# A change to a kernel

A Trainium2 kernel in raw Bass. Each change is traced through the code before it is run; then its result is given, and at the end why.

## The inputs

From the reference program:

~~~python
D_MODEL = 1024
BATCH = 1
SEQ = 1024
DEPTH = 2
DEC_BATCH = 8
DEC_SEQ = 16
PAST_LEN = 256
CHUNK = 64
QBLOCK = 128
RMS_EPS = 1e-6
NEG_BIG = -1e30
RWKV_HEADS = 8
RWKV_HEAD_DIM = 64
RWKV_WIDTH = RWKV_HEADS * RWKV_HEAD_DIM
DECAY_LORA = 64
AAA_LORA = 64
RWKV_SHIFT_WIDTH = 3 * RWKV_WIDTH + DECAY_LORA + AAA_LORA
GN_EPS = 64e-5
MLA_HEADS = 8
MLA_NOPE = 64
MLA_ROPE = 32
MLA_V = 64
MLA_Q_LORA = 384
MLA_KV_LORA = 256
MLA_WIDTH = MLA_HEADS * MLA_V
ROPE_THETA = 10000.0
SB_HEADS = 8
SB_HEAD_DIM = 64
SB_WIDTH = SB_HEADS * SB_HEAD_DIM
N_BRANCH = 3
IN_SIZES = (RWKV_SHIFT_WIDTH, RWKV_WIDTH, MLA_Q_LORA, MLA_KV_LORA, MLA_ROPE, MLA_WIDTH,
            SB_WIDTH, SB_WIDTH, SB_WIDTH, SB_WIDTH, N_BRANCH * D_MODEL)
D_IN = (RWKV_SHIFT_WIDTH + RWKV_WIDTH + MLA_Q_LORA + MLA_KV_LORA + MLA_ROPE + MLA_WIDTH
        + 4 * SB_WIDTH + N_BRANCH * D_MODEL)
RWKV_SIZES = (RWKV_WIDTH, RWKV_WIDTH, RWKV_WIDTH, DECAY_LORA, AAA_LORA)
~~~

The reference program's inputs, by name, type and shape:

~~~text
x_prompt: float32 [1, 1024, 1024]
x_sample: float32 [8, 16, 1024]
state_rwkv_wkv: float32 [2, 8, 8, 64, 64]
state_rwkv_shift: float32 [2, 8, 1, 1664]
cache_mla_ckv: float32 [2, 8, 256, 256]
cache_mla_krope: float32 [2, 8, 256, 32]
cache_sb_k: float32 [2, 8, 256, 8, 64]
cache_sb_v: float32 [2, 8, 256, 8, 64]
c_prompt: float32 [1, 1024]
c_sample: float32 [8, 1024]
w_ada: float32 [2, 1024, 3072]
b_ada: float32 [2, 3072]
norm_g: float32 [2, 1024]
w_in: float32 [2, 1024, 8480]
rwkv_mu: float32 [2, 1664]
rwkv_w0: float32 [2, 512]
rwkv_w_up: float32 [2, 64, 512]
rwkv_a0: float32 [2, 512]
rwkv_a_up: float32 [2, 64, 512]
rwkv_k_k: float32 [2, 512]
rwkv_k_a: float32 [2, 512]
rwkv_r_k: float32 [2, 512]
rwkv_gn_g: float32 [2, 512]
rwkv_gn_b: float32 [2, 512]
w_br_rwkv: float32 [2, 512, 1024]
mla_q_norm: float32 [2, 384]
mla_w_uq: float32 [2, 384, 768]
mla_kv_norm: float32 [2, 256]
mla_w_ukv: float32 [2, 256, 1024]
mla_qn_nope: float32 [2, 64]
mla_qn_rope: float32 [2, 32]
mla_kn_nope: float32 [2, 64]
mla_kn_rope: float32 [2, 32]
w_br_mla: float32 [2, 512, 1024]
w_br_sb: float32 [2, 512, 1024]
w_out: float32 [2, 1024, 1024]
~~~

## The kernel

This version passes the check below. Parts that the changes do not touch are left out, as marked.

~~~python
from contextlib import ExitStack, contextmanager
from dataclasses import dataclass
import numpy as np
import concourse.bass as bass
from concourse import mybir
ALU = mybir.AluOpType
ACT = mybir.ActivationFunctionType
AX = mybir.AxisListType
F32 = mybir.dt.float32
P = 128
D = 1024
KD = D // P
L = 2
TP = 1024
NB = 8
TS = 16
PAST = 256
T = TP + NB * TS
NT = T // P
NPT = TP // P
# ... lines 21 to 23 left out
RW = 1664
W0 = 512
QL, KVL, RP = 384, 256, 32
QK = 96
# ... lines 28 to 80 left out
class InOrder:
    def __init__(self, eng, own):
        self.eng, self.own, self.n = eng, own, {}
    def __call__(self, ins, sem=None):
        sem = self.own if sem is None else sem
        self.n[sem.num] = self.n.get(sem.num, 0) + 1
        ins.then_inc(sem, 1)
# ... lines 88 to 102 left out
            def sb(name, shape, dt=F32):
                return ctx.enter_context(nc.sbuf_tensor(f"{name}_{self.k}", shape, dt))
# ... lines 105 to 110 left out
def build(nc, A, O, only=None):
# ... lines 112 to 114 left out
        S = Stages(nc)
        ps = ctx.enter_context(nc.psum_tensor("banks", [P, 8, 512], F32))
# ... lines 117 to 146 left out
def modulation(nc, S, A, l, ps, con, gates, x_state, hT):
    ident = con("ident")
    V, ACTE = nc.vector, nc.scalar
    NC, NG = 1 + NB, 3 * D // 512
    x_prompt, x_sample, x_copied = x_state
    names = ("c_loaded", "b_loaded", "gates_stored", "w0_loaded", "w1_loaded", "x0_loaded", "x1_loaded", "x2_loaded", "tanh_done", "silu_done", "cT_ready", "cT_copied",
             "mod_ready", "mod_added", "modT_ready", "modT_copied", "rows_ready", "rows_copied", "roots_done", "rstd_done", "xn_done",
             "x_turned", "turned_copied", "vec", "act_own")
    with S.stage(*names) as (block, sb, (c_loaded, b_loaded, gates_stored, w0_loaded, w1_loaded, x0_loaded, x1_loaded, x2_loaded, tanh_done, silu_done, cT_ready, cT_copied,
                                         mod_ready, mod_added, modT_ready, modT_copied, rows_ready, rows_copied, roots_done, rstd_done, xn_done,
                                         x_turned, turned_copied, vec, act_own)):
        w_loaded, x_loaded = (w0_loaded, w1_loaded), (x0_loaded, x1_loaded, x2_loaded)
        mod = sb("mod", [NC, 3 * D])
        X = sb("x_rows", [P, NT, D])
# ... lines 161 to 171 left out
        def _(sp):
# ... lines 173 to 183 left out
            for q in range(3):
                sp.dma_start(X[:, 3 * q:min(3 * q + 3, NPT), :], x_prompt[:, 3 * q:min(3 * q + 3, NPT), :]).then_inc(x_loaded[q], 16)
            sp.dma_start(X[:, NPT, :], x_sample).then_inc(x_loaded[2], 16)
# ... lines 187 to 192 left out
        def _(act):
            own = InOrder(act, act_own)
            act.wait_ge(c_loaded, 16)
            ACTE.activation(th[:, :], c[:, :], ACT.Tanh, scale=0.5).then_inc(tanh_done, 1)
            for q in range(3):
                act.wait_ge(x_loaded[q], 32 if q == 2 else 16)
                for i in range(3 * q, 3 * q + 3):
                    own(ACTE.activation(junk[:, :], X[:, i, :], ACT.Square, accum_out=ss[:, i:i + 1]))
                ACTE.activation(ss[:, 3 * q:3 * q + 3], ss[:, 3 * q:3 * q + 3], ACT.Sqrt, scale=1.0 / D, bias=con("eps")[:, 0:1]).then_inc(roots_done, 1)
                act.wait_ge(rstd_done, q + 1)
                for i in range(3 * q, 3 * q + 3):
                    if i >= 2:
                        act.wait_ge(x_turned, i - 1)
                    ACTE.activation(xn[i % 2][:, :], X[:, i, :], ACT.Copy, scale=ss[:, i:i + 1]).then_inc(xn_done, 1)
# ... lines 207 to 248 left out
        def _(dve):
            own = InOrder(dve, vec)
# ... lines 251 to 287 left out
def project(nc, pe, ps, banks, w, hT, ready, free, first, waits=None):
# ... lines 289 to 303 left out
def rwkv(nc, S, A, O, l, ps, con, hT, yg, zg):
    ident = con("ident")
    with ExitStack() as ctx:
# ... lines 307 to 309 left out
        R = RwkvTiles(
            RW=[keep(f"a_r_and_w{i}", [P, NT, 6, 64]) for i in range(2)], WS=keep("w_sample", [P, P]), BK=keep("b_swapped_and_k", [P, 2, T]), vT=keep("v_transposed", [P, T]),
            bonus=[keep(f"bonus{i}", [P, T]) for i in range(2)], zs=[keep(f"silu_z{i}", [P, T]) for i in range(2)],
            pend=[keep(f"decay_of_chunk{i}", [P, TP // 64 + NB]) for i in range(2)], par=[keep(f"parameters{i}", [P, 14]) for i in range(2)],
            TM=keep("bk_and_vu_rows", [P, NT, 4, P]), SI=keep("scores_r", [P, NPT, 2, P]), SS=keep("scores_r_sample", [P, 2, 2 * P]),
            Z=keep("z_solved", [P, NT, P]), kT=keep("k_shifted", [P, T]), w=[keep(f"w_piece{i}", [P, KD, P]) for i in range(2)],
            wl=keep("w_lora", [P, P]), sh=keep("shift_in", [P, 3, NB]), S0=keep("sample_states", [P, NB * 64]), lora=lora)
        names = ("loaded", "projected", "evacuated", "shifted", "stored", "first_loaded", "vec")
        with S.stage(*names) as (block, sb, (loaded, projected, evacuated, shifted, stored, first_loaded, vec)):
# ... lines 319 to 323 left out
            def _(sp):
# ... lines 325 to 327 left out
                count = load_first(sp, A, l, con, R, None, 0, first_loaded)
# ... lines 329 to 332 left out
                sp.wait_ge(first_loaded, count)
# ... lines 334 to 338 left out
            def _(act):
                for g in range(NTG):
                    act.wait_ge(projected, g + 1)
                    for a, s, b in pad_parts(g):
                        src = ps[:, g, a]
                        if s is None:
                            ins = nc.scalar.activation(pad[:, b], src, ACT.Copy)
                        else:
                            ins = nc.scalar.activation(seqs(pad[:, b])[:, :, 1:], src.rearrange("p (b t) -> p b t", t=TS), ACT.Copy)
                        ins.then_inc(evacuated, 1)
# ... lines 349 to 351 left out
            def _(dve):
                own = InOrder(dve, vec)
# ... lines 354 to 365 left out
class RwkvTiles:
# ... lines 367 to 377 left out
    Z: object
# ... lines 379 to 407 left out
    return rw[:, i, first:first + 2, :].rearrange("p s n -> p (s n)")
def token_shift(nc, own, pad, d, mu, out):
    cur = [pad[:, 1:1 + TP], seqs(pad[:, 1 + TP:PADW])[:, :, 1:]]
    prev = [pad[:, 0:TP], seqs(pad[:, 1 + TP:PADW])[:, :, 0:TS]]
    dd = [d[:, 0:TP], d[:, TP:T].rearrange("p (b t) -> p b t", t=TS)]
    oo = [out[:, 0:TP], out[:, TP:T].rearrange("p (b t) -> p b t", t=TS)]
    for i in range(2):
        own(nc.vector.tensor_tensor(dd[i], prev[i], cur[i], ALU.subtract))
    for i in range(2):
        own(nc.vector.scalar_tensor_tensor(oo[i], dd[i], mu, cur[i], ALU.mult, ALU.add))
HALVES = (slice(0, 64), slice(64, P))
def rwkv_solve(nc, S, A, l, ps, con, T_, h, nx):
    ident = con("ident")
    V, mm = nc.vector, nc.tensor.matmul
# ... lines 422 to 441 stand in the diff
        def step_bank(i):
            return 4 + 2 * (i % 2)
        def akv_bank(i, r):
            return 3
        def step(i, r, a, n):
            return ps[HALVES[r], step_bank(i), a:a + n]
        def inv(i, r, k, a, n):
            return ps[HALVES[r], step_bank(i) + 1, 2 * P * (k % 2) + a:2 * P * (k % 2) + a + n]
        out = inv
        def read_parts(i):
            return ((slice(0, P), step_bank(i)),)
        def akv_parts(i):
            return ((slice(0, P), 3),)
        def inv_parts(i, k):
            return ((slice(0, P), ps[:, step_bank(i) + 1, 2 * P * (k % 2):2 * P * (k % 2) + P]),)
        def out_parts(i, k):
            return ((slice(0, P), ps[:, step_bank(i) + 1, 2 * P * (k % 2):2 * P * (k % 2) + 2 * P]),)
        def by_head(ap):
            return ap.rearrange("p (h n) -> p h n", h=2)
        @block.tensor
        def _(pe):
            def scores(i):
                if not 0 <= i < NT:
                    return
                if i >= 1:
                    pe.wait_ge(masked, i)
                    pe.wait_ge(scores_read, i)
                for q in range(2):
                    for r in range(2):
                        tok = slice(P * i + 64 * r, P * i + 64 * r + 64)
                        a = 1 - r if q == 1 and i < NPT else r
                        for hh, hc in enumerate(HALVES):
                            mm(ps[HALVES[r], hh, P * q:P * q + P].rearrange("p (s n) -> p s n", s=2), BK[hc, q, tok], RW[hc, i, a:a + 4:3, :], start=True, stop=True)
                for r in range(2):
                    tok = slice(P * i + 64 * r, P * i + 64 * r + 64)
                    for hh, hc in enumerate(HALVES):
                        last = mm(ps[HALVES[r], hh, 2 * P:2 * P + 64], RW[hc, i, r, :], BK[hc, 0, tok], start=True, stop=True)
                last.then_inc(scores_ready, 1)
            def rows(i):
# ... lines 481 to 484 left out
                tile, turn = slice(P * i, P * i + P), nc.tensor.transpose
                first, second = slice(P * i, P * i + 64), slice(P * i + 64, P * i + P)
                turn(ps[:, 3, 0:P], rows_of(RW, i, 0), ident)
                turn(ps[:, 3, 3 * P:4 * P], vT[:, tile], ident)
                if i == NPT:
                    turn(ps[:, 3, P:2 * P], BK[:, 0, tile], ident)
                    last = turn(ps[:, 3, 2 * P:3 * P], BK[:, 1, tile], ident)
# ... lines 492 to 497 left out
            def akv(i):
# ... lines 499 to 502 left out
                for hh, hc in enumerate(HALVES):
                    for c, cc in enumerate(HALVES):
                        r = 1 - c if i < NPT else c
                        last = mm(ps[HALVES[r], akv_bank(i, r), 64 * hh:64 * hh + 64], KA[i % 2][cc, hh, :], TM[cc, i, 2, hc], start=True, stop=True)
                last.then_inc(akv_ready, 1)
            def power(i, n):
                for hh in range(2):
                    for r, rc in enumerate(HALVES):
                        m, mt = PW[n][i % 2][rc, hh, 0:64], PW[n][i % 2][rc, hh, 64:P]
                        if n < 2:
                            mm(step(i, r, P * hh, 64), mt, m, start=True, stop=True)
                        else:
                            last = mm(step(i, r, 64 * hh, 64), mt, m, start=True, stop=True)
                    for r, rc in enumerate(HALVES):
                        m, mt = PW[n][i % 2][rc, hh, 0:64], PW[n][i % 2][rc, hh, 64:P]
                        if n < 2:
                            last = mm(step(i, r, P * hh + 64, 64), m, mt, start=True, stop=True)
                last.then_inc(power_ready, 1)
            def inverse(i, k):
                for hh in range(2):
                    for r, rc in enumerate(HALVES):
                        p = P8[rc, hh, :] if k == 2 else PW[k + 1][i % 2][rc, hh, 0:64]
                        last = mm(inv(i, r, k, 64 * hh, 64), p, ET[i % 2][rc, hh, :], start=True, stop=True)
                last.then_inc(e_ready, 1)
            def turn(i, k):
                if not 0 <= i < NT:
                    return
                if k == 0:
                    pe.wait_ge(masked, i + 1)
                    if i >= 2:
                        pe.wait_ge(w_copied, i - 1)
                    power(i, 0)
                elif k <= 2:
                    pe.wait_ge(power_copied, 3 * i + k)
                    power(i, k)
                    if k == 2:
                        pe.wait_ge(e_added, 3 * i + 1)
                    inverse(i, k - 1)
                elif k == 3:
                    pe.wait_ge(power_copied, 3 * i + 3)
                    pe.wait_ge(e_added, 3 * i + 2)
                    inverse(i, 2)
                elif k == 4:
                    pe.wait_ge(e_added, 3 * i + 3)
                    pe.wait_ge(akv_copied, i + 1)
                    for hh in range(2):
# ... lines 549 to 568 stand in the diff
                    pe.wait_ge(xg_copied, i + 1)
                    nc.tensor.transpose(ps[:, step_bank(i), 0:P], WP[i % 2][:, :], ident).then_inc(w_ready, 1)
            scores(0)
            rows(0)
            for i in range(NT + 1):
                turn(i, 0)
                turn(i - 1, 5)
                scores(i + 1)
                turn(i, 1)
# ... lines 578 to 584 stand in the diff
                turn(i, 4)
        @block.scalar
        def _(act):
            copy = nc.scalar.activation
            def rows(i):
                if not 0 <= i < NT:
                    return
                act.wait_ge(rows_ready, i + 1)
                copy(RH[i % 2][:, :, 0:64], by_head(ps[:, 3, 0:P]), ACT.Copy)
                if i < NPT:
                    copy(TM[64:P, i, 3, :], ps[64:P, 3, 3 * P:4 * P], ACT.Copy)
                copy(TM[:, i, 0:3, :].rearrange("p q n -> p (q n)"), ps[:, 3, P:4 * P], ACT.Copy).then_inc(rows_copied, 1)
            def power(i, n):
                if not 0 <= i < NT:
                    return
                act.wait_ge(power_ready, 3 * i + n + 1)
                dst, w = (PW[n + 1][0], 2 * P) if n < 2 else (P8, P)
                for rc, bank in read_parts(i):
                    last = copy(dst[rc, :, :].rearrange("p h n -> p (h n)"), ps[rc, bank, 0:w], ACT.Copy)
                last.then_inc(power_copied, 1)
            def akv(i):
                if not 0 <= i < NT:
                    return
                act.wait_ge(akv_ready, i + 1)
                for rc, bank in akv_parts(i):
                    last = copy(RH[i % 2][rc, :, 64:P], by_head(ps[rc, bank, 0:P]), ACT.Copy)
                last.then_inc(akv_copied, 1)
            def x_and_g(i):
# ... lines 613 to 622 stand in the diff
                act.wait_ge(w_ready, i + 1)
                if i == NPT:
                    copy(WS[:, :], ps[:, step_bank(i), 0:P], ACT.Copy).then_inc(w_copied, 1)
                else:
                    copy(RW[:, i, 2:6:3, :], ps[:, step_bank(i), 0:P].rearrange("p (s n) -> p s n", s=2), ACT.Copy).then_inc(w_copied, 1)
# ... lines 628 to 633 stand in the diff
                w(i - 1)
                x_and_g(i)
                rows(i + 1)
        @block.vector
        def _(dve):
            own = InOrder(dve, vec)
            def bc(name):
                return con(name).unsqueeze(1).broadcast_to([P, 2, 64])
            def mask(i, k):
                if not 0 <= i < NT:
                    return
                s, low = i % 2, ps[:, 0:2, 2 * P:2 * P + 64]
                if k == 0:
                    dve.wait_ge(scores_ready, i + 1)
# ... lines 648 to 650 left out
                elif k == 1:
                    for r, rc in enumerate(HALVES):
                        src = ps[rc, 0:2, 0:2 * P].rearrange("p h (q s n) -> p h q s n", q=2, s=2)[:, :, :, 1, :]
                        if i == NPT:
                            dst = SS[rc, :, :].rearrange("p h (q n) -> p h q n", q=2)[:, :, :, 64 * r:64 * r + 64]
                        else:
                            dst = SI[rc, i, :, :].rearrange("p h (q n) -> p h q n", q=2)
                            if r == 0:
                                dst = dst[:, :, ::-1, :]
                        tri = con("tri16" if i == NPT else "tri64")[rc].unsqueeze(1).unsqueeze(1).broadcast_to([64, 2, 2, 64])
                        last = V.tensor_tensor(dst, src, tri, ALU.mult)
                    last.then_inc(scores_read, 1)
                elif k == 2:
# ... lines 664 to 666 left out
                elif k == 3:
                    if i == NPT:
                        return
                    if i >= 2:
                        dve.wait_ge(xg_ready, i - 1)
                    V.tensor_tensor(LO[s][:, :, :], low, bc("below16"), ALU.mult)
                else:
                    if i >= 2:
                        dve.wait_ge(xg_ready, i - 1)
                    own(V.tensor_tensor(PW[0][s][:, :, 64:P], ps[:, 0:2, 0:64], bc("up16"), ALU.mult))
                    own(V.tensor_tensor(ET[s][:, :, :], PW[0][s][:, :, 64:P], bc("ident64"), ALU.add), masked)
            def inverse(i, k):
                if not 0 <= i < NT:
                    return
                dve.wait_ge(e_ready, 3 * i + k + 1)
                for rc, e in inv_parts(i, k):
                    ins = V.tensor_tensor(ET[i % 2][rc, :, :], ET[i % 2][rc, :, :], by_head(e), ALU.add)
                own(ins, e_added)
            def solved(i, k):
                if not 0 <= i < NT:
# ... lines 687 to 703 stand in the diff
                        ins = V.tensor_tensor(Q[rc, :, :], g[rc, :, :], by_head(q), ALU.add)
                    own(ins, q_added)
            for k in (0, 2, 3, 4, 1):
                mask(0, k)
            for i in range(NT + 1):
# ... lines 709 to 719 stand in the diff
FILL = [(kind, g) for kind in ("lw", "la", "k", "r", "ss", "v", "bs", "z") for g in range(NTG)]
FILL_AT = {u: n for n, u in enumerate(FILL)}
FILL_SIZE = [KD if kind in "zkrv" else 1 for kind, g in FILL]
FILL_LEAD, FILL_MID, FILL_END = 24, 1, 4
NCK = TP // 64
Y_GROUPS = ((NPT, NT), (0, 3), (3, 6), (6, NPT))
def fill_chunk(n):
    end = sum(FILL_SIZE[:n + 1]) - FILL_LEAD
    return -1 if end <= 0 else min(NCK, -(-end // (FILL_MID + FILL_END)) - 1)
GATE_FILL = [("g", n) for n in range(2 * NTG)]
GATE_LEAD, GATE_MID, GATE_END = 18, 1, 1
def gate_chunk(n):
    end = KD * (n + 1) - GATE_LEAD
    return -1 if end <= 0 else min(NCK, -(-end // (GATE_MID + GATE_END)) - 1)
def rwkv_fused(nc, S, A, O, l, ps, con, hT, yg, zg, R, h, nx):
    ident = con("ident")
    V, ACTE = nc.vector, nc.scalar
    MU, W0C, A0, KK, KA, RK, GG, GB, OMU, OKA = 0, 3, 4, 5, 6, 7, 8, 9, 10, 13
    scan, prep = h is not None, nx is not None
    names = ("w0_loaded", "w1_loaded", "par_done", "fill_ready", "free0", "free1", "summed", "exps_done",
             "z_sigmoid", "shifted", "squared", "maxed", "rooted", "prod_done", "r_done", "k_stored", "rv_stored",
             "state_out", "u_ready", "u_added", "y_ready", "y_copied", "s_ready", "s_scaled",
             "stat_in", "stat_out", "y_normed", "y_turned", "y_gated", "y_stored", "z_gated", "sd_made", "g_sigmoid", "g_made", "g_stored", "vec", "act_own")
    with S.stage(*names) as (block, sb, (w0_loaded, w1_loaded, par_done, fill_ready, free0, free1, summed, exps_done,
                                         z_sigmoid, shifted, squared, maxed, rooted, prod_done, r_done, k_stored, rv_stored,
                                         state_out, u_ready, u_added, y_ready, y_copied, s_ready, s_scaled,
                                         stat_in, stat_out, y_normed, y_turned, y_gated, y_stored, z_gated, sd_made, g_sigmoid, g_made, g_stored, vec, act_own)):
# ... lines 747 to 762 left out
        if scan:
            RW, TM, SI, SS, Z = R.RW[h % 2], R.TM, R.SI, R.SS, R.Z
            Y = Z
            ST = sb("state", [P, P])
            S0 = R.S0
            SN = R.S0
            SD = sb("state_decayed", [P, P])
# ... lines 770 to 819 left out
        def _(pool):
            G = nc.gpsimd
            if scan:
                pool.wait_ge(z_sigmoid, 1)
                G.tensor_tensor(R.zs[h % 2][:, :], R.zs[h % 2][:, :], t[2][:, :], ALU.mult).then_inc(z_gated, 1)
            for n in range(NCK):
                if scan and n + 1 < NCK:
                    pool.wait_ge(s_scaled, n + 3)
                    G.tensor_tensor(SD[:, :], ST[:, :], R.pend[h % 2][:, n + 1:n + 2].broadcast_to([P, P]), ALU.mult).then_inc(sd_made, 1)
                if prep and n == 12:
# ... lines 830 to 832 left out
                    G.tensor_tensor(R.bonus[nx % 2][:, :], rT[:, :], vT[:, :], ALU.mult)
        @block.tensor
        def _(pe):
            mm = nc.tensor.matmul
            place = [0, 0]
            def fill(count):
                while count > 0 and place[0] < len(fills):
# ... lines 840 to 842 left out
                    if k == 0:
                        if n >= 2 and prep:
                            pe.wait_ge(free[n % 2], n // 2)
                        elif n >= 2:
# ... lines 847 to 857 left out
                    elif kind == "la":
                        last = mm(dst, wl[64:P, :], R.lora[64:P, c], start=True, stop=True)
                    elif kind in ("ss", "bs"):
                        last = mm(dst, con("blockones"), t[2][:, c], start=True, stop=True)
                    elif kind == "g":
# ... lines 863 to 873 left out
            def turns(q, bank, at=0):
                for x, i in enumerate(range(*Y_GROUPS[q])):
# ... lines 876 to 928 left out
        def _(act):
            own = InOrder(act, act_own)
            def evacuate(n):
# ... lines 932 to 941 left out
                elif kind == "la":
                    ACTE.activation(aT[:, c], src, ACT.Sigmoid, bias=par[:, A0:A0 + 1]).then_inc(free[n % 2], 1)
                elif kind == "z":
                    ACTE.activation(R.zs[nx % 2][:, c], src, ACT.Copy).then_inc(free[n % 2], 1)
                elif kind == "bs":
                    if g == 0:
                        act.wait_ge(r_done, 1)
                    ACTE.activation(rT[:, c], src, ACT.Copy).then_inc(free[n % 2], 1)
                else:
                    j = mu_of[kind]
                    mu = par[:, MU + j:MU + j + 1]
                    if g == 0:
# ... lines 954 to 957 left out
                        ACTE.activation(seqs(um[:, 1 + TP:PADW])[:, :, 0], sh[:, j, :], ACT.Copy, scale=mu)
                    for a, s, b in pad_parts(g):
                        if s is None:
                            ACTE.activation(um[:, b], ps[:, n % 2, a], ACT.Copy, scale=mu)
                        else:
                            ACTE.activation(seqs(um[:, b])[:, :, 1:], ps[:, n % 2, a].rearrange("p (b t) -> p b t", t=TS), ACT.Copy, scale=mu)
                    ACTE.activation(raw_of[kind][:, c], src, ACT.Copy).then_inc(free[n % 2], 1)
# ... lines 965 to 967 left out
            for n in range(-1, NCK + 1):
# ... lines 969 to 996 left out
                if scan and n % 2 == 1 and 0 <= n < NCK:
# ... lines 998 to 1000 left out
                    ACTE.activation(Y[0:64, i, :], ps[0:64, ub, 0:P], ACT.Copy)
                    ACTE.activation(Y[64:P, i, :], ps[64:P, ub + 1, 0:P], ACT.Copy).then_inc(y_copied, 1)
# ... lines 1003 to 1009 left out
        def _(dve):
            own = InOrder(dve, vec)
# ... lines 1012 to 1022 left out
            def sums(q):
                Yg, sg, m = group(q)
                own(V.tensor_reduce(sg, Yg, AX.X, ALU.add))
# ... lines 1026 to 1028 left out
                own(V.tensor_reduce(sg, sq[:, 0:m, :], AX.X, ALU.add), stat_in)
# ... lines 1030 to 1042 left out
            if scan:
# ... lines 1044 to 1048 left out
                for hh in range(2):
                    hc = slice(64 * hh, 64 * hh + 64)
                    for bank, dst in ((4 + hh, U[:, hc]), (6 + hh, y0[:, hc])):
                        own(V.tensor_tensor(wide[0][:, :, :], ps[:, bank, :].rearrange("p (b n) -> p b n", n=64), seq, ALU.mult))
                        own(V.tensor_reduce(dst, wide[0][:, :, :].rearrange("p b n -> p n b"), AX.X, ALU.add))
                own(V.tensor_tensor(U[:, :], U[:, :], Z[:, i, :], ALU.add), u_added)
# ... lines 1055 to 1070 left out
            for n in range(NCK + 1):
                if n == 0:
                    latent_gates(-1)
                if scan and n < NCK:
# ... lines 1075 to 1077 left out
                    own(V.tensor_tensor(TM[uc, i, 2 + c, :], Z[uc, i, :], ps[uc, 4 + c - 2 * (i % 2), 0:P], ALU.add), u_added)
# ... lines 1079 to 1081 left out
                    for hh in range(2):
                        hc = slice(64 * hh, 64 * hh + 64)
                        ins = V.scalar_tensor_tensor(ST[hc, hc], ps[hc, 6, hc], R.pend[h % 2][hc, n:n + 1], SD[hc, hc], ALU.mult, ALU.add)
                    own(ins, s_scaled)
# ... lines 1086 to 1139 left out
def latent_attention(nc, S, A, O, l, ps, con, hT, yg, zg, q_rope):
    ident = con("ident")
    V, mm = nc.vector, nc.tensor.matmul
    NL = QL + KVL + RP
    with ExitStack() as ctx:
        latT = ctx.enter_context(nc.sbuf_tensor("latentT", [P, 2, ROWS], F32))
        cqT = ctx.enter_context(nc.sbuf_tensor("cqT", [P, 3, T], F32))
        names = ("wa_loaded", "wb_loaded", "loaded", "cached_loaded", "wz0_loaded", "wz1_loaded", "wr_loaded", "z_ready", "z_sigmoid", "z_made", "z_stored0", "z_stored1",
                 "projected", "copied", "rooted", "normed", "turned", "turned_read", "stored0", "stored1", "kr_stored", "kr_turned", "kr_read", "kr_done",
                 "r_raw", "r_squared", "r_summed", "r_rooted", "r_scaled", "r_turned", "r_made", "r_stored", "vec", "act_own")
        with S.stage(*names) as (block, sb, (wa_loaded, wb_loaded, loaded, cached_loaded, wz0_loaded, wz1_loaded, wr_loaded, z_ready, z_sigmoid, z_made, z_stored0, z_stored1,
                                             projected, copied, rooted, normed, turned, turned_read, stored0, stored1, kr_stored, kr_turned, kr_read, kr_done,
                                             r_raw, r_squared, r_summed, r_rooted, r_scaled, r_turned, r_made, r_stored, vec, act_own)):
# ... lines 1153 to 1207 left out
            def _(pe):
# ... lines 1209 to 1218 left out
                def turn(i):
                    pe.wait_ge(normed, i + 1)
                    if i >= 1:
                        pe.wait_ge(turned_read, i)
                    for q in range(3):
                        nc.tensor.transpose(ps[:, 4, P * q:P * q + P], lat[i % 2][:, P * q:P * q + P], ident)
                    for q in range(2):
                        nc.tensor.transpose(ps[:, 5, P * q:P * q + P], lat[i % 2][:, QL + P * q:QL + P * q + P], ident)
                    nc.tensor.transpose(ps[0:RP, 5, 2 * P:3 * P], lat[i % 2][:, QL + KVL:NL], ident).then_inc(turned, 1)
                for i in range(NT):
                    if i >= 2:
                        pe.wait_ge(copied, i - 1)
                    for b, (a, e) in enumerate(((0, QL), (QL, NL))):
# ... lines 1232 to 1236 left out
                    if i >= 1:
                        turn(i - 1)
                turn(NT - 1)
# ... lines 1240 to 1270 left out
            def _(act):
                own = InOrder(act, act_own)
# ... lines 1273 to 1276 left out
                def norms(i):
# ... lines 1278 to 1281 left out
                    own(nc.scalar.activation(raw[i % 2][:, 0:QL], ps[:, b, 0:QL], ACT.Copy))
                    own(nc.scalar.activation(raw[i % 2][:, QL:NL], ps[:, b + 1, 0:NL - QL], ACT.Copy), copied)
                    for j, (a, e) in enumerate(parts):
# ... lines 1285 to 1287 left out
                for i in range(NT):
# ... lines 1289 to 1292 left out
                    nc.scalar.activation(cqT[:, :, c], ps[:, 4, 0:3 * P].rearrange("p (q n) -> p q n", q=3), ACT.Copy)
                    nc.scalar.activation(latT[:, :, c], ps[:, 5, 0:2 * P].rearrange("p (q n) -> p q n", q=2), ACT.Copy)
                    own(nc.scalar.activation(kr[:, c], ps[0:RP, 5, 2 * P:3 * P], ACT.Copy), turned_read)
# ... lines 1296 to 1310 left out
            def _(dve):
                own = InOrder(dve, vec)
# ... lines 1313 to 1317 left out
                for i in range(NT):
# ... lines 1319 to 1323 left out
                    for j, (a, e) in enumerate(parts):
# ... lines 1325 to 1351 left out
def latent_pairs(nc, S, A, O, l, ps, con, latT, cqT, yg, zg, q_rope):
    ident = con("ident")
    V, mm, Copy = nc.vector, nc.tensor.matmul, ACT.Copy
# ... lines 1355 to 1363 left out
    for x, p in enumerate(LA_PREP):
# ... lines 1365 to 1367 left out
    for h in range(1, HP):
        steps = [(x, "norm", h, p) for x, p in enumerate(LA_PREP)] + [(v, "value", h, q) for v, q in zip(LA_VALUE_STEPS, LA_VALUES)]
        for step, kind, hh, p in sorted(steps, key=lambda e: (e[0], e[1])):
            fills.append((kind, hh, p, NU * (h - 1) + step))
    fills.sort(key=lambda f: (f[3], f[3] >= 0 and f[0]))
    START = sum(f[3] < 0 for f in fills)
    bank, norms = [], []
    for n, (kind, h, p, step) in enumerate(fills):
        if n < START:
            bank.append((6, 7, 0, 1, 2, 3)[n % 6])
        elif kind == "norm":
# ... lines 1379 to 1383 left out
        at_step[step].append(n)
    norm_no = {n: x for x, n in enumerate(norms)}
    uses = [bank[:n].count(bank[n]) for n in range(len(fills))]
    find = {(f[0], f[1], f[2]): n for n, f in enumerate(fills)}
# ... lines 1388 to 1398 left out
    names = ("once_loaded", "w0_loaded", "w1_loaded", "qa_loaded", "qb_loaded", "gate0_loaded", "gate1_loaded",
             "fill_ready", "free0", "free1", "free2", "free3", "free6", "free7", "squared", "summed", "rooted", "spread", "zeroed",
             "scores_ready", "max_done", "exps_done", "scaled", "ring_ready", "ring_free", "gated",
             "y0_stored", "y1_stored", "y2_stored", "vec")
    with S.stage(*names) as (block, sb, (once_loaded, w0_loaded, w1_loaded, qa_loaded, qb_loaded, gate0_loaded, gate1_loaded,
                                         fill_ready, free0, free1, free2, free3, free6, free7, squared, summed, rooted, spread, zeroed,
                                         scores_ready, max_done, exps_done, scaled, ring_ready, ring_free, gated,
                                         y0_stored, y1_stored, y2_stored, vec)):
        free = {0: free0, 1: free1, 2: free2, 3: free3, 6: free6, 7: free7}
        w_loaded, gate_loaded, y_stored = (w0_loaded, w1_loaded), (gate0_loaded, gate1_loaded), (y0_stored, y1_stored, y2_stored)
        K = [sb(f"keysT{hh}", [QK, ROWS]) for hh in range(2)]
        Q = [sb(f"queriesT{hh}", [QK, T]) for hh in range(2)]
        VR = sb("values", [P, NRT, P])
        QS = [sb(f"queries_by_sequence{hh}", [QK, NB, 32]) for hh in range(2)]
        E = [sb(f"exponentials{i}", [P, TP]) for i in range(3)]
        ET = sb("exponentialsT", [P, 4, 2, 4, P])
# ... lines 1415 to 1433 left out
        def _(sp):
# ... lines 1435 to 1442 left out
            def rope(h, low):
# ... lines 1444 to 1448 left out
                for hh in range(2):
                    r = 64 * (h % 2) + 32 * hh
                    sp.dma_start(Q[hh][64:QK, c], q_rope[h // 2, r:r + 32, c]).then_inc(qb_loaded if low else qa_loaded, 16)
# ... lines 1452 to 1484 left out
        def _(pool):
            def by_sequence(h):
# ... lines 1487 to 1492 left out
                for hh in range(2):
                    for b in range(NB):
                        ins = nc.gpsimd.tensor_copy(QS[hh][:, b, TS * (b % 2):TS * (b % 2) + TS], Q[hh][:, TP + TS * b:TP + TS * b + TS])
                ins.then_inc(spread, 1)
# ... lines 1497 to 1509 left out
        def _(pe):
            def begin(n):
                kind, h, p, step = fills[n]
# ... lines 1513 to 1516 left out
            def raw(n):
                kind, h, (what, i), step = fills[n]
# ... lines 1519 to 1534 left out
            def value_rows(n):
                kind, h, (first, count), step = fills[n]
# ... lines 1537 to 1542 left out
            def scores(u):
# ... lines 1544 to 1549 left out
                if kind == "s":
# ... lines 1551 to 1561 left out
                    last = mm(ps[:, b0, PAST:NK], Q[hh][:, TP:T], K[hh][:, TP:T], start=False, stop=True, skip_group_check=True)
                else:
# ... lines 1564 to 1568 left out
                    for a in range(0, n, 512):
                        e = min(a + 512, n)
                        last = mm(ps[:, b0 + a // 512, 0:e - a], Q[hh][:, P * i:P * i + P], K[hh][:, a:e], start=True, stop=True)
# ... lines 1572 to 1575 left out
            def turns(u):
                pe.wait_ge(scaled, u + 1)
                for g in range(groups(u)):
                    take_ring(("t", u, g))
                    for q, a in enumerate(range(512 * g, min(512 * g + 512, width(u)), P)):
# ... lines 1581 to 1630 left out
        def _(act):
# ... lines 1632 to 1646 left out
            def value_rows(n):
# ... lines 1648 to 1652 left out
                do(VR[:, first:first + count, :].rearrange("p i n -> p (i n)"), ps[:, bank[n], 0:P * count], Copy).then_inc(free[bank[n]], 1)
# ... lines 1654 to 1660 left out
            def columns(u):
                if u >= U:
                    return
                for g in range(groups(u)):
# ... lines 1665 to 1669 left out
                    do(ET[:, s % 4, units[u][3], 0:cnt, :].rearrange("p q n -> p (q n)"), ps[:, ring_bank(("t", u, g)), 0:P * cnt], Copy).then_inc(ring_free, 1)
            def rows(u):
# ... lines 1672 to 1680 left out
                do(OT[:, row_cols(j)], ps[:, ring_bank(("o", u)), 0:P], Copy).then_inc(ring_free, 1)
# ... lines 1682 to 1704 left out
        def _(dve):
# ... lines 1706 to 1708 left out
            def norm(n):
# ... lines 1710 to 1721 left out
                for to, gain, c, at in jobs:
                    for hh in range(2):
                        hc = slice(64 * hh, 64 * hh + 64)
                        ins = V.scalar_tensor_tensor(to[hh][0:64, c], ps[hc, bank[n], at], par[hc, gain:gain + 1], rs[x % 2][hc, at], ALU.mult, ALU.mult)
                ins.then_inc(free[bank[n]], 1)
# ... lines 1727 to 1757 left out
def stick_breaking(nc, S, A, O, l, ps, con, hT, yg):
    ident = con("ident")
    V, Copy, mm = nc.vector, ACT.Copy, nc.tensor.matmul
# ... lines 1761 to 1767 left out
    bank = [(4, 5, FB)[n % 3] if n < 9 else FB for n in range(NTG * len(pieces))]
# ... lines 1769 to 1784 left out
    before = [sum(groups(x) for x in range(u)) for u in range(len(units) + 1)]
# ... lines 1786 to 1790 left out
    with S.stage(*names) as (block, sb, (w0_loaded, w1_loaded, w2_loaded, kc_loaded, vc_loaded, fill_ready, free4, free5, free7, zeroed, spread,
# ... lines 1792 to 1796 left out
        Q = [sb(f"sb_queriesT{i}", [P, T]) for i in range(2)]
        K = [sb(f"sb_keysT{i}", [P, T]) for i in range(2)]
        VR = [sb(f"sb_values{i}", [P, NT, P]) for i in range(2)]
# ... lines 1800 to 1802 left out
        QS = sb("sb_queries_by_sequence", [P, NB, 32])
# ... lines 1804 to 1806 left out
        G = [sb(f"pass{i}", [P, TP]) for i in range(3)]
# ... lines 1808 to 1883 left out
        def _(pool):
            def by_sequence(h):
# ... lines 1886 to 1890 left out
                for b in range(NB):
                    tok = slice(TP + TS * b, TP + TS * b + TS)
                    ins = nc.gpsimd.tensor_copy(QS[:, b, TS * (b % 2):TS * (b % 2) + TS], Q[h % 2][:, tok])
                ins.then_inc(spread, 1)
# ... lines 1895 to 1910 left out
        def _(pe):
# ... lines 1912 to 1926 left out
            def z(u):
# ... lines 1928 to 1943 left out
                else:
                    n = P * (i + 1)
                    for a in range(0, n, 512):
                        e = min(a + 512, n)
                        for hh, hc in enumerate(half):
                            ins = mm(ps[:, 2 * hh + a // 512, 0:e - a], Q[h % 2][hc, P * i:P * i + P], K[h % 2][hc, a:e], start=True, stop=True)
                            if e == n:
                                ins.then_inc(z_ready, 1)
# ... lines 1952 to 2002 left out
        def _(act):
            copy = nc.scalar.activation
            def evacuate(n):
# ... lines 2006 to 2018 left out
                if kind == "q":
                    ins = copy(Q[h % 2][:, c], src, Copy, scale=0.125)
                elif kind == "k":
                    ins = copy(K[h % 2][:, c], src, Copy)
                elif kind == "v":
                    ins = copy(VR[h % 2][:, 3 * g:3 * g + 3, :].rearrange("p i n -> p (i n)"), src, Copy)
                else:
# ... lines 2026 to 2028 left out
                    ins = copy(zraw[:, c], src, Copy)
                ins.then_inc(free[bank[n]], 1)
            def sigmoids(u):
# ... lines 2032 to 2038 left out
                copy(B[u % 3][:, 0:n], zbank(u)[:, 0:n], ACT.Sigmoid).then_inc(taken, 1)
            def columns(u):
                if not 0 <= u < len(units):
                    return
                for g in range(groups(u)):
# ... lines 2044 to 2048 left out
                    copy(WT[:, slot(u, g) % 4, units[u][3], 0:cnt, :].rearrange("p q n -> p (q n)"), ps[:, 4 + m % 2, 0:P * cnt], Copy).then_inc(turned_copied, 1)
            def rows(u):
# ... lines 2051 to 2057 left out
                copy(OT[h % 2][:, c], ps[:, OUT, 0:P], Copy).then_inc(o_copied, 1)
# ... lines 2059 to 2088 left out
TQ = T // 4
def merge(nc, S, A, l, ps, con, hT, yg, gates, x_tile):
    V, mm = nc.vector, nc.tensor.matmul
# ... lines 2092 to 2094 left out
    with S.stage(*names) as (block, sb, (y0_loaded, y1_loaded, wg0_loaded, wg1_loaded, wb0_loaded, wb1_loaded, gate_sums, branch_sums, y_sums, h_sums,
# ... lines 2096 to 2158 left out
        def _(pool):
            own = InOrder(pool, pool_own)
            G = nc.gpsimd
            def combine(w, s, half, sem):
# ... lines 2163 to 2166 left out
                own(G.tensor_tensor(s[:, 2], a12, s[:, 1], ALU.subtract), sem)
# ... lines 2168 to 2184 left out
        def _(pe):
            def product(bank, w, b, first, last):
                half = w.shape[1]
                for k in range(half):
                    ins = mm(ps[:, bank, 0:TQ], w[:, k, :], b[:, k, :], start=(first and k == 0), stop=(k == half - 1), skip_group_check=True)
                ins.then_inc(products, 1)
# ... lines 2191 to 2245 left out
        def _(act):
            do = nc.scalar.activation
            def keep(u, j, dst, bank):
                act.wait_ge(products, 14 * u + j)
                do(dst, ps[:, bank, 0:TQ], ACT.Copy).then_inc(kept, 1)
# ... lines 2251 to 2323 left out
def lay_out(i):
# ... lines 2325 to 2340 left out
    vec = [i["rwkv_mu"][:, W0 * j:W0 * j + W0] for j in range(3)]
# ... lines 2342 to 2393 left out
~~~

## The check

Each version is built for the chip and then run in the instruction-level simulator with its race detector on. The run must end, and the outputs must be finite and agree with the reference within bounds. A version can fail by a data race, a semaphore race, a deadlock, NaN or inf, wrong values, a read of memory that it has not written, or a refusal by the build. The simulator fills memory that was never written with NaN and refuses most reads of bytes that still belong to an earlier tile.

## Change 1, to the kernel above

~~~diff
--- before.py
+++ after.py
@@ -422,20 +422,22 @@
     RW, BK, vT, WS = T_.RW[h % 2], T_.BK, T_.vT, T_.WS
     TM, SI, SS, Z = T_.TM, T_.SI, T_.SS, T_.Z
     names = ("rows_ready", "rows_copied", "scores_ready", "sc_masked", "masked", "akv_ready", "akv_copied", "power_ready", "power_copied",
-             "e_ready", "e_added", "xg_ready", "xg_copied", "q_ready", "q_added", "w_rows", "w_ready", "w_copied", "scores_read", "first_loaded", "vec", "act_own")
+             "e_ready", "e_added", "xg_ready", "xg_copied", "x2_ready", "x2_copied", "q_ready", "q_added", "w_rows", "w_ready", "w_copied", "scores_read", "first_loaded", "vec", "act_own")
     with S.stage(*names) as (block, sb, (rows_ready, rows_copied, scores_ready, sc_masked, masked, akv_ready, akv_copied, power_ready, power_copied,
-                                         e_ready, e_added, xg_ready, xg_copied, q_ready, q_added, w_rows, w_ready, w_copied, scores_read, first_loaded, vec, act_own)):
+                                         e_ready, e_added, xg_ready, xg_copied, x2_ready, x2_copied, q_ready, q_added, w_rows, w_ready, w_copied, scores_read, first_loaded, vec, act_own)):
         KA = [sb(f"scores_ka{s}", [P, 2, 64]) for s in range(2)]
         PW = [[sb(f"power1_{s}", [P, 2, P]) for s in range(2)], [sb("power2", [P, 2, P])] * 2, [sb("power4", [P, 2, P])] * 2]
         P8 = sb("power8", [P, 2, 64])
         ET = [sb(f"inverseT{s}", [P, 2, 64]) for s in range(2)]
         LO = [sb(f"off_diagonal{s}", [P, 2, 64]) for s in range(2)]
         RH = [sb(f"rhs{s}", [P, 2, P]) for s in range(2)]
-        XG = [sb(f"x_and_g{s}", [P, 3 * P]) for s in range(2)]
+        XG = [sb(f"x_and_g{s}", [P, 4 * P]) for s in range(2)]
+        X2 = sb("x_squared", [P, 2, 64])
         Q = sb("q", [P, 2, P])
         WP = [sb(f"w_rows{s}", [P, P]) for s in range(2)]
         X = [xg[:, 0:P].rearrange("p (h n) -> p h n", h=2) for xg in XG]
         G = [xg[:, P:3 * P].rearrange("p (h n) -> p h n", h=2) for xg in XG]
+        XT = [xg[:, 3 * P:4 * P].rearrange("p (h n) -> p h n", h=2) for xg in XG]
         @block.sync
         def _(sp):
             sp.wait_ge(first_loaded, load_first(sp, A, l, con, T_, h, nx, first_loaded))
@@ -549,20 +551,27 @@
                         if i < NPT:
                             for r, rc in enumerate(HALVES):
                                 mm(step(i, r, 64 * hh, 64), LO[i % 2][rc, hh, :], ET[i % 2][rc, hh, :], start=True, stop=True)
+                            for r, rc in enumerate(HALVES):
+                                mm(step(i, r, 3 * P + 64 * hh, 64), ET[i % 2][rc, hh, :], LO[i % 2][rc, hh, :], start=True, stop=True)
                         for r, rc in enumerate(HALVES):
                             last = mm(step(i, r, P + P * hh, P), ET[i % 2][rc, hh, :], RH[i % 2][rc, hh, :], start=True, stop=True)
                     last.then_inc(xg_ready, 1)
-                elif k <= 7:
+                elif k <= 6:
                     if i == NPT:
                         return
                     if k == 5:
                         pe.wait_ge(xg_copied, i + 1)
+                        for hh in range(2):
+                            for r, rc in enumerate(HALVES):
+                                last = mm(out(i, r, 0, 64 * hh, 64), XT[i % 2][rc, hh, :], X[i % 2][rc, hh, :], start=True, stop=True)
+                        last.then_inc(x2_ready, 1)
                     else:
-                        pe.wait_ge(q_added, 2 * i + k - 5)
+                        pe.wait_ge(x2_copied, i + 1)
+                        pe.wait_ge(q_added, i + 1)
                     for hh in range(2):
                         for r, rc in enumerate(HALVES):
-                            rhs = G[i % 2][rc, hh, :] if k == 5 else Q[rc, hh, :]
-                            last = mm(out(i, r, k, P * hh, P), X[i % 2][rc, hh, :], rhs, start=True, stop=True)
+                            lhsT, rhs = (X[i % 2], G[i % 2]) if k == 5 else (X2, Q)
+                            last = mm(out(i, r, k, P * hh, P), lhsT[rc, hh, :], rhs[rc, hh, :], start=True, stop=True)
                     last.then_inc(q_ready, 1)
                 else:
                     pe.wait_ge(w_rows, i + 1)
@@ -578,7 +587,6 @@
                 turn(i - 1, 6)
                 akv(i)
                 turn(i, 2)
-                turn(i - 1, 7)
                 turn(i, 3)
                 rows(i + 1)
                 turn(i - 1, 8)
@@ -613,10 +621,19 @@
                 if not 0 <= i < NT:
                     return
                 act.wait_ge(xg_ready, i + 1)
-                a = 0 if i < NPT else P
+                a, b = (0, 4 * P) if i < NPT else (P, 3 * P)
                 for rc, bank in read_parts(i):
-                    last = copy(XG[i % 2][rc, a:3 * P], ps[rc, bank, a:3 * P], ACT.Copy)
+                    last = copy(XG[i % 2][rc, a:b], ps[rc, bank, a:b], ACT.Copy)
                 last.then_inc(xg_copied, 1)
+            def x_squared(i):
+                if not 0 <= i < NPT:
+                    return
+                act.wait_ge(x2_ready, i + 1)
+                if i >= 1:
+                    act.wait_ge(q_ready, 2 * i)
+                for rc, e in inv_parts(i, 0):
+                    last = copy(X2[rc, :, :].rearrange("p h n -> p (h n)"), e, ACT.Copy)
+                last.then_inc(x2_copied, 1)
             def w(i):
                 if not 0 <= i < NT:
                     return
@@ -628,6 +645,7 @@
             rows(0)
             for i in range(NT + 1):
                 power(i, 0)
+                x_squared(i - 1)
                 power(i, 1)
                 akv(i)
                 power(i, 2)
@@ -687,17 +705,17 @@
                     return
                 g = G[i % 2]
                 if i == NPT:
-                    if k == 7:
+                    if k == 6:
                         dve.wait_ge(xg_copied, i + 1)
                         V.tensor_copy(by_head(Z[:, i, :]), g[:, :, 64:P])
                         own(V.tensor_copy(by_head(WP[i % 2][:, :]), g[:, :, 0:64]), w_rows)
                     return
-                dve.wait_ge(q_ready, 3 * i + k - 4)
-                if k == 7:
+                dve.wait_ge(q_ready, 2 * i + k - 4)
+                if k == 6:
                     for rc, q in out_parts(i, k):
-                        V.tensor_tensor(by_head(Z[rc, i, :]), g[rc, :, 64:P], by_head(q)[:, :, 64:P], ALU.add)
+                        V.tensor_tensor(by_head(Z[rc, i, :]), Q[rc, :, 64:P], by_head(q)[:, :, 64:P], ALU.add)
                     for rc, q in out_parts(i, k):
-                        ins = V.tensor_tensor(by_head(WP[i % 2][rc, :]), g[rc, :, 0:64], by_head(q)[:, :, 0:64], ALU.add)
+                        ins = V.tensor_tensor(by_head(WP[i % 2][rc, :]), Q[rc, :, 0:64], by_head(q)[:, :, 0:64], ALU.add)
                     own(ins, w_rows)
                 else:
                     for rc, q in out_parts(i, k):
@@ -709,11 +727,10 @@
                 solved(i - 1, 5)
                 mask(i + 1, 0)
                 inverse(i, 0)
-                solved(i - 1, 6)
                 inverse(i, 1)
                 mask(i + 1, 2)
                 mask(i + 1, 3)
-                solved(i - 1, 7)
+                solved(i - 1, 6)
                 inverse(i, 2)
                 mask(i + 1, 4)
                 mask(i + 1, 1)
~~~

### Trace

1. Hunks in order.
 - Names: adds semaphores `x2_ready`, `x2_copied`; `XG` grows to `[P, 4 * P]`; new `X2` `[P, 2, 64]`, single copy; `XT` is a view of columns 384:512 of `XG`.
 - PE k=4: extra matmuls into `step(i, r, 3 * P + 64 * hh, 64)`, columns 384:512 of bank 4 or 6.
 - PE k=5: waits `xg_copied`, writes the X2 product to `out(i, r, 0, ...)`, increments `x2_ready`, then writes the q product. k=6: waits `x2_copied` and `q_added`, uses `X2` and `Q`. The k=7 turn is removed.
 - ACT: `x_and_g` copies 0:512, or 128:384 for the sample tile; new `x_squared`, called between `power(i, 0)` and `power(i, 1)`.
 - DVE: `q_ready` is counted two per tile; the last step adds to `Q` instead of `g`; `solved(i - 1, 6)` moves to the place of k=7.

2. Is the algebra kept? With M = Xᵀ, the old chain gave G + M(G + M(G + MG)). The new one gives Q = G + MG, then Q + M²Q = (I + M + M² + M³)G, the same sum. `X` is LOᵀ·ET, so M = ETᵀ·LO, which is what `mm(step(i, r, 3 * P + ...), ET, LO)` leaves as `XT`. `mm(out(..0..), XT, X)` is XTᵀ·X = X·X, and used as lhsT it applies M². The values agree.

3. Are shapes and places legal? Bank 4 holds X at 0:128, G at 128:384, XT at 384:512, exactly 512 fp32 values. PSUM to SBUF copies run on ScalarE in F32. The sample tile does not write XT and copies only `(P, 3 * P)`, so no unwritten bytes are read. Growth is 2·512 + 512 = 1536 bytes per partition; the total cannot be formed.

4. Semaphore counts, tile 0: k=5 makes `q_ready` 1 and DVE waits 2·0+5−4 = 1; k=6 makes it 2 and DVE waits 2. Tile 4: 9 and 10. Tile 7: 15 and 16. `q_added` rises once per tile; PE waits i+1. `x2_ready` and `x2_copied` rise once per prompt tile. All agree.

5. Could the order deadlock? For trip i PE runs turn(i,0), turn(i−1,5), scores(i+1), turn(i,1), turn(i−1,6). ACT runs power(i,0), x_squared(i−1), power(i,1). x_squared(i−1) needs turn(i−1,5), which comes after turn(i,0) and needs only `xg_copied` from the previous trip. Its other wait, `q_ready` ≥ 2(i−1), is k=6 of tile i−2, also from the previous trip. DVE does solved(i−1,5) before inverse(i,0), and PE does k=5 before turn(i,1). On trip 9 `x_squared(8)` returns and PE skips k=5 and 6 for tile 8, while DVE still writes `w_rows`. No cycle.

6. Are the SBUF buffers safe? `X2` for tile i is written after `q_ready` ≥ 2i, so k=6 of tile i−1 has read it. `Q` for tile i is written after DVE itself waited for k=6 of tile i−1. The DVE read of `Q` in k=6 follows the PE chain through `q_added` and `q_ready`, so the same-engine read after write is covered. `XG[i % 2]` is rewritten after turn(i,4), which waits `e_added` 3i+3; that increment follows solved(i−1,6), hence all work on tile i−2. These close.

7. PSUM bytes of `inv`. For tile 0 the second bank is 5. X2 takes columns 0:128, k=5 takes 256:512 (k%2 = 1), k=6 takes 0:256. X2 overwrites the region of inverse k=2, whose DVE read was awaited by `e_added` at turn 4. k=6 overwrites X2 only after `x2_copied`. By bytes nothing overlaps out of order.

8. The bank itself is another matter. The Trainium skill's PSUM page says two engines touching one bank in the same 32-partition quadrant at once raise `PSUM_COLLISION`, disjoint columns and read against read included, and that the guard must be by bank × quadrant. Question: does anything keep ACT's X2 read apart from the k=5 products? PE issues the X2 matmuls, `last.then_inc(x2_ready, 1)`, and goes straight on to `mm(out(i, r, k, P * hh, P), ...)` with k=5, in bank 5, all partitions, with no wait between. ACT runs `act.wait_ge(x2_ready, i + 1)` and copies `ps[:, 5, 0:128]`.

9. Try the other ACT wait as a guard. `act.wait_ge(q_ready, 2 * i)` is skipped for tile 0. For tile 4 it is 8, reached by k=6 of tile 3; k=5 of tile 4 would make it 9. It therefore does not cover this tile's k=5. In the other direction, PE waits `x2_copied` only at k=6. So PE's write of bank 5, columns 256:512, and ACT's read of columns 0:128 are unordered in every quadrant, on all eight prompt tiles (bank 7 for odd ones).

10. A second pair: DVE `solved(i, 5)` waits `q_ready` 2i+1 and reads bank 5, columns 256:512. ACT's copy of X2 from bank 5 waits on nothing from DVE, and DVE on nothing from `x2_copied`. Two reads by ScalarE and VectorE of one bank are unordered too. If ACT is late in `power(i, 0)`, the first pair may separate in time, but then the copy drifts toward the DVE read.

11. Compare the passing pattern: in the old k=5,6,7 chain each product into this bank waited for `q_added`, and inverse k waits for `e_added` of k−1, so alternate halves of the bank were never in use by two engines. The new X2 product is the first to share the bank with an open access.

12. Weighing: values, counts, SBUF reuse and deadlock close. What remains is the unguarded bank 5/7, absent from any semaphore chain on every schedule and met first on tile 0. The forecast is a data race in the form of a PSUM bank conflict between PE's k=5 write and ACT's X2 read, with the ACT/DVE pair behind it. Should conflicts be judged only by bytes, the version would come through, as step 7 shows.

Verdict before the run: it fails with a data race (chance of passing: 23 in 100).

### Result

The version failed with a data race.

~~~text
PsumBankConflict: PSUM bank conflict (core 0): Activation READ(banks) and the earlier PE WRITE(banks) both use PSUM bank 5, partitions 0-31, and nothing orders them: the earlier instruction is PE instruction #379 and engine Activation is only synchronized with PE instructions through #376.
Prior Instruction I-1183 :  PE Matmult out=[dt.float32@banks_set+2944:[[4096, 64], [1, 128]]] in=[dt.float32@x_and_g0_5_set+256:[[512, 64], [1, 128]], dt.float32@x_and_g0_5_set+64:[[512, 64], [1, 64]]] start_tensor_calc=True stop_tensor_calc=True tile_size=(64, 64) tile_position=(0, 0) 
Current Instruction I-1945 : ACT Activation wait:S[x2_ready_5]>=1 out=[dt.float32@x_squared_5_set:[[128, 128], [1, 128]]] in=[dt.float32@banks_set+2560:[[4096, 128], [1, 128]], 0, 1, 0] func=ActivationFunctionType.Copy  update:S[x2_copied_5]++1
~~~

## Trying a fix

Steps 8 and 9 found this. ACT's copy of bank 5 from 2560 is synchronized through PE #376, the matmul raising `x2_ready`; PE #379 writes 2944, a k=5 product. The wait on `x2_copied` belongs before these products, which also orders step 10's DVE read.

~~~diff
--- before.py
+++ after.py
@@ -566,6 +566,6 @@
                                 last = mm(out(i, r, 0, 64 * hh, 64), XT[i % 2][rc, hh, :], X[i % 2][rc, hh, :], start=True, stop=True)
                         last.then_inc(x2_ready, 1)
+                        pe.wait_ge(x2_copied, i + 1)
                     else:
-                        pe.wait_ge(x2_copied, i + 1)
                         pe.wait_ge(q_added, i + 1)
                     for hh in range(2):
~~~

ACT's read now ends before the k=5 products start, and DVE reads them only after `q_ready`, so all three engines are ordered on banks 5 and 7. The new risk is a deadlock, but `x_squared(i - 1)` needs only `turn(i, 0)`, the X2 product and `q_ready` from the previous trip, all issued before PE waits. Program order keeps k=6 behind the moved wait. Left-out lines and a hidden second fault remain a small risk. Chance of passing: 91 in 100.

The patched version passed the check.

The run confirms that moving the wait removes the reported conflict and leaves no other that the check finds; the patched version was not run on a chip. The patch cures the fault: DVE's k=5 read is ordered too, through `q_ready`. It gives up the overlap of ACT's X2 copy with the k=5 products. `wait_ge(x2_copied, i + 1)` at k=6 is rightly gone, since PE has already waited for that count.

## Why change 1 failed

The guard must be per bank × quadrant, and disjoint columns do not replace it: the message reports the conflict by bank and partitions, and the Trainium skill's PSUM page gives the rule per bank × quadrant. Before the change, k=5 was the tile's first product into this bank after the inverses, whose last read PE had awaited through `e_added` at turn 4. No ACT read touched the bank.

A chip could be harmed too, if the two accesses overlap in time (not run): that page says a TensorE write overlapping a ScalarE read there raises `PSUM_COLLISION` and mostly corrupts the read.

The trace in hindsight. The forecast was right. Steps 8 and 9 decided it: a wait on `x2_ready` or on `q_ready` of 2i never covers this tile's k=5.

Step 11 is false in its wording: "each product into this bank waited for `q_added`" and "inverse k waits for `e_added` of k−1". The old k=5 waited for `xg_copied`, with `e_added` 3i+3 awaited at turn 4; inverse 0 waits for no `e_added`.

The failing run settles step 12's doubt whether conflicts are judged only by bytes: they are not. Step 10's ACT/DVE pair is not reported, but the failing code orders neither read. The patched version does: ACT's read precedes the k=5 products, and DVE's read follows them.

To carry over. When a change adds a second PSUM product to a bank and another engine evacuates the first, check that the next matmuls into that bank in the same 32-partition quadrants are ordered against the evacuation, even if the columns are disjoint; a semaphore raised between the two products orders only the earlier one.
